# A change to a kernel

A Trainium2 kernel in raw Bass. Each change is traced through the code before it is run; then its result is given, and at the end why.

## The inputs

From the reference program:

~~~python
D_MODEL = 1024
BATCH = 1
SEQ = 1024
DEPTH = 1
DEC_BATCH = 8
DEC_SEQ = 8
PAST_LEN = 8192
PAGE_SIZE = 128
EPS = 1e-6
CONV_W = 4
LRU_WIDTH = D_MODEL
LRU_BLOCKS = 16
LRU_BLOCK = LRU_WIDTH // LRU_BLOCKS
LRU_C = 8.0
GLA_HEADS = 4
GLA_DK = D_MODEL // (2 * GLA_HEADS)
GLA_DV = D_MODEL // GLA_HEADS
GLA_RANK = 16
GLA_TAU = 16.0
GLA_CHUNK = 64
SSD_HEADS = 16
SSD_HEADDIM = D_MODEL // SSD_HEADS
SSD_WIDTH = SSD_HEADS * SSD_HEADDIM
SSD_GROUPS = 2
SSD_STATE = 64
SSD_CHUNK = 64
SSD_CONV_CH = SSD_WIDTH + 2 * SSD_GROUPS * SSD_STATE
MEM_TOKENS = 256
XA_HEADS = 4
XA_HD = D_MODEL // XA_HEADS
D_FF = 256 * (-(-(8 * D_MODEL) // (3 * 256)))
N_BRANCH = 3
IN_SIZES = (LRU_WIDTH, LRU_WIDTH,
            GLA_HEADS * GLA_DK, GLA_HEADS * GLA_DK, GLA_HEADS * GLA_DV, GLA_HEADS * GLA_DV, GLA_RANK,
            SSD_WIDTH, SSD_CONV_CH, SSD_HEADS,
            N_BRANCH * D_MODEL)
N_IN = sum(IN_SIZES)
kernel_name = 'hybrid_lru_gla_ssd_decoder_step'
~~~

The reference program's inputs, by name, type and shape:

~~~text
x_prompt: float32 [1, 1024, 1024]
x_sample: float32 [8, 8, 1024]
mem_prompt: float32 [1, 256, 1024]
state_lru_h: float32 [1, 8, 1024]
state_lru_conv: float32 [1, 8, 3, 1024]
state_gla_S: float32 [1, 8, 4, 128, 256]
state_ssd_h: float32 [1, 8, 16, 64, 64]
state_ssd_conv: float32 [1, 8, 3, 1280]
cache_mem_k: float32 [1, 8, 256, 4, 256]
cache_mem_v: float32 [1, 8, 256, 4, 256]
norm_mix: float32 [1, 1024]
w_in: float32 [1, 1024, 10528]
lru_conv_w: float32 [1, 4, 1024]
lru_conv_b: float32 [1, 1024]
lru_wa: float32 [1, 16, 64, 64]
lru_ba: float32 [1, 1024]
lru_wx: float32 [1, 16, 64, 64]
lru_bx: float32 [1, 1024]
lru_lambda: float32 [1, 1024]
w_lru_out: float32 [1, 1024, 1024]
gla_w_alpha: float32 [1, 16, 512]
gla_b_alpha: float32 [1, 512]
gla_norm: float32 [1, 256]
w_gla_out: float32 [1, 1024, 1024]
ssd_conv_w: float32 [1, 4, 1280]
ssd_conv_b: float32 [1, 1280]
ssd_dt_bias: float32 [1, 16]
ssd_a_log: float32 [1, 16]
ssd_d: float32 [1, 16]
ssd_norm: float32 [1, 1024]
w_ssd_out: float32 [1, 1024, 1024]
w_mix_out: float32 [1, 1024, 1024]
norm_xattn: float32 [1, 1024]
norm_mem: float32 [1, 1024]
w_xq: float32 [1, 1024, 1024]
w_xk: float32 [1, 1024, 1024]
w_xv: float32 [1, 1024, 1024]
w_xo: float32 [1, 1024, 1024]
norm_ffn: float32 [1, 1024]
w_ffn_gate: float32 [1, 1024, 2816]
w_ffn_up: float32 [1, 1024, 2816]
w_ffn_down: float32 [1, 2816, 1024]
norm_final: float32 [1024]
~~~

## The kernel

This version passes the check below. Parts that the changes do not touch are left out, as marked.

~~~python
from contextlib import ExitStack
import concourse.bass as bass
from concourse import mybir
F32 = mybir.dt.float32
F32R = mybir.dt.float32r
ALU = mybir.AluOpType
ACT = mybir.ActivationFunctionType
AX_X = mybir.AxisListType.X
P = 128
D = 1024
DT = D // P
LP = 1024
NB = 8
LS = 8
TS = NB * LS
T = LP + TS
TT = LP // P
# ... lines 18 to 21 left out
GH, DK, DV, GCH = 4, 128, 256, 64
# ... lines 23 to 26 left out
XH, XD = 4, 256
# ... lines 28 to 36 left out
GELU_C = 0.7978845608028654
# ... lines 38 to 48 left out
R_NMIX, R_NX, R_NFFN, R_NFIN, R_NMEM, R_NSSD, R_GLA, NROW = 40, 41, 42, 43, 44, 45, 46, 47
Q_CONV, Q_CW, Q_CB, QROW = 0, 24, 28, 29
def gap_parts(b, tiles, gaps):
    parts, steps = {}, 3 * DT
    todo = [(t, g) for t in tiles for g in range(len(GROUPS))]
    at = 0
    for gap, n in gaps:
        parts[gap] = []
        while n:
            m = min(n, steps - at)
            parts[gap].append((f"og{b}_{todo[0][0]}", *todo[0], at, at + m))
            at, n = at + m, n - m
            if at == steps:
                at = 0
                todo.pop(0)
    assert not todo and at == 0
    return parts
GAPS = {}
for _h in range(GH):
# ... lines 68 to 74 stand in the diff
    for _c in range(TT + 1):
        OWN_BANK |= {f"go{_h}_{_c}:0": _c % 2, f"go{_h}_{_c}:1": 2, f"go{_h}_{_c}:2": 3}
for _q in range(2 * TT):
    OWN_BANK |= {f"sy{_q}:{_i}": _i for _i in range(3)}
for _b in range(NB):
    OWN_BANK |= {f"si{_b}": _b % 2, f"ub{_b}": 2 + _b % 2, f"uc{_b}": 4}
OWN_BANK |= {f"xt{_c}:{_i}": 2 * (_c % 2) + _i for _c in range(TT + 1) for _i in range(2)}
# ... lines 82 to 88 stand in the diff
OWN_BANK |= {f"og1_{_t}:{_g}": 4 + (_t * len(GROUPS) + _g) % 2 for _t in range(DT) for _g in range(len(GROUPS))}
GAPS |= gap_parts(2, range(DT), [(("q", -1, 0), 72)] + [(("q", _q, _i), 12) for _q in range(2 * TT) for _i in range(2)]
                  + [(("s", _b), 12 if _b in (-1, 0, 1, 3, 4, 6) else 0) for _b in range(-1, NB)]
                  + [(("s", NB), 24), (("s", NB + 1), 24)])
OWN_BANK |= {f"yt{_c}:{_a}": 2 * (_c % 3) + _a for _c in range(TT + 1) for _a in range(2)}
def plan():
    w, jobs = [], []
    def memory(behind):
        if behind in MEM_JOB:
            kind, t = MEM_JOB[behind]
            use([("x" + kind[1], t * P)], f"{kind}{t}", n=1)
    def gap(key):
        for name, t, g, first, end in GAPS[key]:
            if first == 0:
                jobs.append(f"{name}:{g}")
            if first == 0 and g == 0:
                w.append(("in", C_GATE + int(name[2]) * D + t * P, f"{name}:2"))
# ... lines 106 to 142 left out
    for h in range(GH):
        banks(f"ga{h}")
        use([("in", C_Q + h * P)], f"gq{h}")
        use([("in", C_K + h * P)], f"gk{h}")
        for v in range(2):
            use([("in", C_R + h * DV + v * P)], f"gr{h}_{v}")
        use([("in", C_V + h * DV), ("in", C_V + h * DV + P)], f"gv{h}", n=5)
        banks(f"gt{h}")
        jobs.append(f"go{h}_0:1")
        gap((h, 0))
        jobs.append(f"go{h}_0:2")
        for c in range(TT):
            if c:
                gap((h, c))
            if c + 1 < TT:
                jobs.append(f"go{h}_{c + 1}:2")
            jobs.extend([f"go{h}_{c}:0", f"go{h}_{c + 1}:1"])
        for p in range(NB // 2):
# ... lines 161 to 166 stand in the diff
    out_jobs(1, "gla_out")
    jobs.append("dtt")
    for t in range(CT):
        use([("in", C_XBC + t * P)], f"sx{t}")
        if t:
            banks(f"st{t - 1}")
    for t in range(DT):
        use([("in", C_Z + t * P)], f"sz{t}")
        banks(f"zt{t - 1}" if t else "qt")
    banks(f"zt{DT - 1}")
    gap(("q", -1, 0))
    for q in range(2 * TT):
        banks(f"sy{q}", 2 + q % 2)
        gap(("q", q, 0))
        gap(("q", q, 1))
    jobs.extend(["si0", "po"])
    gap(("s", -1))
    q = 2 * TT
    for b in range(NB):
        jobs.extend([f"ub{b}"] + ([f"si{b + 1}"] if b + 1 < NB else [f"sy{q}:0", f"sy{q + 1}:0"]) + [f"uc{b}"])
        gap(("s", b))
    for i in range(2):
        gap(("s", NB + i))
# ... lines 190 to 244 left out
for _name in JOBS:
    _bank = OWN_BANK.get(_name, _turn)
    if _name not in OWN_BANK:
        _turn = (_turn + 1) % RING
    JOB[_name] = (_bank, _uses[_bank])
# ... lines 250 to 256 left out
def build(nc, ins, outs):
    I, O = ins, outs
    ctx = ExitStack()
    with ctx:
# ... lines 261 to 265 left out
        NPQ = -(-CT * QROW // 8) * 8
# ... lines 267 to 271 left out
        HALF = 4 * DT * T
# ... lines 273 to 276 left out
        YA = at("YA", [P, 2 * DT, T], F32, 2 * HALF)
# ... lines 278 to 310 left out
        PV = sb("PV", [P, DT, NROW])
        SMALL = 4 * HALF + 8 * SLOTS * DT * P
        PQ = at("PQ", [P, CT, QROW], F32, SMALL)
        SC = at("SC", [P, DT, 3], F32, SMALL + 4 * NPQ)
# ... lines 315 to 317 left out
        NSC = sb("NSC", [P, DT])
        LAM = sb("LAM", [P, 4, DT])
        EPSC = sb("EPSC", [P, 1])
        ST = sb("ST", [P, 48])
        def wk(i, n=WT, off=0):
            return WK[:, i * WT + off:i * WT + off + n]
# ... lines 324 to 427 left out
            if s < 3:
                return (Wf[:, s, i] for i in range(2))
            return (Wh[:, (W_UNITS + s) % SLOTS, KH * i:KH * i + KH] for i in range(2))
        def raw(u, i):
            return Wr[:, (W_UNITS + 2 * u + i) % SLOTS]
        def weights_in(eng, u, i):
            n = W_UNITS + 2 * u + i
            eng.wait_ge(w_loaded[n % SLOTS], 16 * (n // SLOTS + 1))
        def staged(c):
            return (X[:, KH + 2:KH + 4], X[:, 0:2])[c % 2]
        x_mid = nc.dram_tensor("x_mid", (DT, P, T), F32, kind="Internal").ap()
        f_scr = nc.dram_tensor("f_scr", (FT, P, T), F32, kind="Internal").ap()
        NSUM, NSQ = DT + 1, DT + 2
        SUM_GROUPS = [(0, 512), (512, 512), (1024, 64)]
        def XC(t):
# ... lines 443 to 448 stand in the diff
        merged = nc.dram_tensor("merged", (3, DT, P, T), F32, kind="Internal").ap()
        gates = nc.dram_tensor("gates", (2, DT, P, T), F32, kind="Internal").ap()
        def stage(t):
            return YA[:, 2 * DT - 2 + t % 2] if t < 2 * (GH - 1) else wk(3)[:, 0:T]
        dt_scr = nc.dram_tensor("dt_scr", (SH, T), F32, kind="Internal").ap()
        cum_scr = nc.dram_tensor("cum_scr", (TT + 1, SH, P), F32, kind="Internal").ap()
        x_scr = nc.dram_tensor("x_scr", ((TT + 1) * P, D), F32, kind="Internal").ap()
        z_scr = nc.dram_tensor("z_scr", ((TT + 1) * P, D), F32, kind="Internal").ap()
        ps_ready = [sem(f"ps_ready{i}") for i in range(RING)]
        ps_free = [sem(f"ps_free{i}") for i in range(RING)]
        w_loaded = [sem(f"w_loaded{i}") for i in range(SLOTS)]
        w_split = sem("w_split")
        w_hi = sem("w_hi")
        masks = sem("masks")
# ... lines 463 to 484 left out
        def branch_done(eng, b):
            if b == 0:
                eng.wait_ge(S("y_lo"), DT)
            elif b == 1:
                eng.wait_ge(S("gy_lo"), GH)
# ... lines 490 to 511 left out
        def S(name):
            if name not in sems:
                sems[name] = sem(name)
            return sems[name]
        LATE = {"wx2": ("l0", 2 * DT),
                "si_mm": ("l0_free", DT),
# ... lines 518 to 541 left out
        def _(sp):
# ... lines 543 to 549 left out
            def first_vectors():
# ... lines 551 to 564 left out
                sp.dma_start(wk(0)[R_GLA:R_GLA + 1, 0:GH * DK], I["gla_b_alpha"]).then_inc(packs, 16)
                sp.dma_start(wk(0)[R_GLA:R_GLA + 1, GH * DK:GH * DK + DV], I["gla_norm"]).then_inc(packs, 16)
# ... lines 567 to 571 left out
            def gate_blocks():
                for i, name in enumerate(("lru_wa", "lru_wx")):
                    blocks = I[name][0].rearrange("(t two) i j -> two i t j", two=2)
                    for h in range(2):
                        col = 64 * (i if h == 0 else 1 - i)
                        sp.dma_start(YA[64 * h:64 * h + 64, DT:2 * DT, col:col + 64],
# ... lines 578 to 652 left out
        def _(pool):
            chain = [0]
            def link(ins):
                chain[0] += 1
                ins.then_inc(masks, 1)
                pool.wait_ge(masks, chain[0])
            def select(tile, compare, pattern, base, cm, fill=0.0):
                link(pool.affine_select(out=tile, in_=tile, pattern=pattern, compare_op=compare, fill=fill,
# ... lines 661 to 773 left out
        def _(pe):
# ... lines 775 to 800 left out
            def fill(gap):
                for name, t, g, first, end in GAPS[gap]:
                    w = FIRST_W["in", C_GATE + int(name[2]) * D + t * P]
                    t0, n = GROUPS[g]
                    if first == 0:
                        pe.wait_ge(w_split, w + 1)
                        free_bank(pe, f"{name}:{g}")
                    for s in range(first, end):
                        L, R = ((Wh, Hh), (Wh, Hl), (Wl, Hh))[s % 3]
                        mm = pe.matmul(bank(f"{name}:{g}")[:, 0:n], L[:, w % SLOTS, s // 3, :], R[:, s // 3, t0:t0 + n],
                                       start=(s == 0), stop=(s == 3 * DT - 1), skip_group_check=True)
                    if end == 3 * DT:
                        done(mm, f"{name}:{g}")
# ... lines 814 to 848 left out
            def project_tokens(name, w, Ah=Hh, Al=Hl):
                pe.wait_ge(w_split, w + 2)
                slots = slice(w % SLOTS, w % SLOTS + 2) if w % SLOTS < SLOTS - 1 else slice(0, SLOTS, SLOTS - 1)
                for c in range(TT + 1):
# ... lines 853 to 855 left out
                    for k in range(DT):
                        for i, (A, W) in enumerate(((Ah, Wh), (Al, Wh), (Ah, Wl))):
                            mm = pe.matmul(bank(f"{name}:{c // 2}")[0:n, (c % 2) * 256:(c % 2) * 256 + 256]
                                           .rearrange("p (a m) -> p a m", a=2),
                                           A[:, k, c * P:c * P + n], W[:, slots, k, :],
# ... lines 861 to 873 left out
            def head_gates(t):
                if t:
                    pe.wait_ge(S("l0_free"), t)
                for g, (t0, n) in enumerate(GROUPS):
                    for h in range(2):
# ... lines 879 to 883 left out
                        mm = pe.matmul(out[:, 0:n], YA[rows, DT + t, 0:P], XC(t)[rows, t0:t0 + n], start=True, stop=True)
# ... lines 885 to 951 left out
            pe.wait_ge(S("cb"), DT)
# ... lines 953 to 962 left out
            def log_gates(h):
                read(pe, "low:2")
                pe.wait_ge(S(f"wal{h % 2}"), 48 * (h // 2 + 1))
                for g, (t0, n) in enumerate(GROUPS):
                    rows = slice(32 * g, 32 * g + 16)
                    free_bank(pe, f"ga{h}:{g}")
                    done(pe.matmul(bank(f"ga{h}:{g}")[:, 0:n], CB[rows].rearrange("p k c -> p (k c)")[:, h % 2 * P:h % 2 * P + P],
                                   wk(3)[rows, t0:t0 + n], start=True, stop=True), f"ga{h}:{g}")
            def turn_last(h):
# ... lines 972 to 974 left out
                for v in range(2):
                    mm = turn(PM[:, 1, v * P:v * P + TS], YA[0:TS, 2 * h + 1, 256 + v * P:256 + (v + 1) * P], TS)
                mm.then_inc(S("ot"), 1)
            log_gates(0)
            for h in range(GH):
                A = [YA[:, i] for i in (2 * h, 2 * h + 1, DT + 2 * h, DT + 2 * h + 1)]
                pe.wait_ge(w_split, FIRST_W["in", C_Q + h * P] + 1)
                for g in range(len(GROUPS)):
                    project_group(f"gq{h}", FIRST_W["in", C_Q + h * P], g, Hh, Hl)
                    if h and g == 0:
                        turn_last(h - 1)
                project(f"gk{h}", FIRST_W["in", C_K + h * P], Hh, Hl)
# ... lines 987 to 991 left out
                turn_tile(f"gt{h}", A[0])
                att = lambda c: A[1][:, c % 2 * P:c % 2 * P + P]
                on = lambda c: A[1][:, 256 + c % 2 * DV:256 + (c % 2 + 1) * DV]
                St = lambda e: A[2 + e % 4 // 2][:, (e % 2 + e % 4 // 2 * 2) * DV:(e % 2 + e % 4 // 2 * 2 + 1) * DV]
                QZ = A[2][:, 512:1024].rearrange("p (b t) -> p b t", b=NB)
                KEm = A[0][0:TS, 0:D].rearrange("p (b d) -> p b d", b=NB)
                Sb = lambda b: (A[3][:, 0:DV], A[3][:, DV:2 * DV], A[1][:, 768:1024], A[2][:, DV:2 * DV])[b % 4]
# ... lines 999 to 1022 left out
                fill((h, 0))
# ... lines 1024 to 1026 left out
                for c in range(TT):
                    name = f"go{h}_{c}"
                    if c:
                        fill((h, c))
# ... lines 1031 to 1051 left out
                for p in range(NB // 2):
                    fill((h, TT, p))
# ... lines 1054 to 1062 left out
                            done(mm, f"{name}:2")
                    if p == 0:
                        read(pe, f"{name}:1")
                        free_bank(pe, f"{name}:0")
                        pe.matmul(bank(f"{name}:0")[0:n, 0:DV], att(c)[0:n, 0:n], V[0:n, c, :], start=True, stop=False,
                                  skip_group_check=True)
                    for b in (2 * p, 2 * p + 1):
                        gla_state_in(pe, h, b)
                        mm = pe.matmul(bank(f"{name}:0")[0:n, 0:DV], QZ[:, b, :], Sb(b), start=False,
                                       stop=(b == NB - 1), skip_group_check=True)
                        if b < NB - 1:
                            mm.then_inc(S("sb_int"), 1)
                        else:
                            done(mm, f"{name}:0")
                    if p == 1:
# ... lines 1078 to 1083 stand in the diff
            out_jobs(1, "gla_out")
            bT, cT = wk(0), wk(1)
            b_tok = wk(2).rearrange("p (c n) -> p c n", c=TT + 1)
            pe.wait_ge(S("dt_in"), 112)
            free_bank(pe, "dtt")
            for c in range(TT + 1):
                n = P if c < TT else TS
                mm = turn(bank("dtt")[0:n, c * SH:(c + 1) * SH], wk(6)[0:SH, c * P:c * P + n], SH)
            done(mm, "dtt")
            for t in range(CT):
                project(f"sx{t}", FIRST_W["in", C_XBC + t * P], Hh, Hl)
                if t:
                    pe.wait_ge(S("s_act"), t)
                    turn_tile(f"st{t - 1}", wk(4) if t - 1 < DT else bT)
            for t in range(DT + 1):
# ... lines 1099 to 1179 left out
            fill(("q", -1, 0))
            for q in range(2 * TT):
# ... lines 1182 to 1186 left out
                fill(("q", q, 0))
                fill(("q", q, 1))
# ... lines 1189 to 1202 left out
            fill(("s", -1))
            for b in range(NB):
# ... lines 1205 to 1234 left out
                fill(("s", b))
            q = 2 * TT
            fill(("s", NB))
            turn_y(q)
            turn_y(q + 1)
            fill(("s", NB + 1))
# ... lines 1241 to 1487 left out
        def _(act):
            chain = [0]
            def link(ins):
                chain[0] += 1
                ins.then_inc(act_chain, 1)
                act.wait_ge(act_chain, chain[0])
            def sync_chain():
                act.wait_ge(act_chain, chain[0])
            def all_groups(name, dst, func, bias=0.0, scale=1.0):
                for g, (t0, n) in enumerate(GROUPS):
                    ready(act, f"{name}:{g}")
                    freed(act.activation(dst[:, t0:t0 + n], bank(f"{name}:{g}")[:, 0:n], func, bias=bias, scale=scale),
# ... lines 1500 to 1505 left out
            def copy_gates_by_group(gap):
                for name, t, g, first, end in GAPS[gap]:
# ... lines 1508 to 1517 left out
            def copy_gates(gap):
                for name, t, g, first, end in GAPS[gap]:
                    if end < 3 * DT:
                        continue
                    t0, n = GROUPS[g]
                    if g == 0 and t >= 2:
                        gate_stored(act, 1, t - 2 if t < 2 * GH - 1 else t - 1)
                    ready(act, f"{name}:{g}")
                    freed(act.activation(stage(t)[:, t0:t0 + n], bank(f"{name}:{g}")[:, 0:n], ACT.Copy), f"{name}:{g}")
                    if g == 2:
                        for i in range(3):
                            read(act, f"{name}:{i}")
                        act.dma_start(gates[0, t], stage(t)).then_inc(S(f"m_put{t % 2}"), 16)
# ... lines 1531 to 1539 left out
            def out_jobs(b):
# ... lines 1541 to 1556 left out
                def memory_root():
                    act.wait_ge(S("mem_in"), 16)
                    for i in range(2):
                        link(act.activation(KVh[:, DT - 1, 0:D], MR[:, i], ACT.Square, accum_out=ST[:, 30 + i:31 + i]))
                    act.activation(ST[:, 30:32], ST[:, 30:32], ACT.Sqrt, bias=EPSC[:], scale=1.0 / D)\
                        .then_inc(S("act_step"), 1)
                if b > 0:
# ... lines 1564 to 1570 left out
                    for t in range(DT):
                        act.wait_ge(S(f"m_get{t % 2}"), 32 * ((b - 1) * DT // 2 + t // 2 + 1))
                        act.activation(wk(t % 2)[:, 0:T], wk(t % 2)[:, 0:T], ACT.Tanh, scale=0.5).then_inc(S("og_th"), 1)
# ... lines 1574 to 1584 left out
                for t in range(DT if b == 0 else 0):
# ... lines 1586 to 1589 left out
                    if t + 1 < DT:
                        all_groups(f"og{b}_{t + 1}", wk(t % 2), ACT.Tanh, scale=0.5)
# ... lines 1592 to 1611 left out
            def roots_x(c):
                n = P if c < TT else TS
                act.wait_ge(S(f"x_in{c % 3}"), 16 * (c // 3 + 1))
                link(act.activation(YA[0:n, 0, 0:D], XS(c)[0:n], ACT.Square, accum_out=ST[0:n, c:c + 1]))
                if c == 0:
                    act.wait_ge(S("dve_step"), STEP["eps"])
                act.activation(ST[0:n, c:c + 1], ST[0:n, c:c + 1], ACT.Sqrt, bias=EPSC[0:n],
# ... lines 1619 to 1628 left out
            act.activation(LAM[:, 0], LAM[:, 0], ACT.Exp, scale=-1.0).then_inc(S("act_step"), 1)
            xin = WK[:, 0:HIST + LP + NB * (HIST + LS)]
            xin_p = xin[:, 0:HIST + LP]
            xin_s = xin[:, HIST + LP:].rearrange("p (b c) -> p b c", b=NB)
            def copy_lx(t):
                name = f"lx{t}"
                if t:
                    act.wait_ge(S("conv"), t)
                else:
                    read(act, f"xt{TT}:1")
                for g, (t0, n) in enumerate(GROUPS):
                    np_ = min(n, LP - t0)
                    ready(act, f"{name}:{g}")
                    ins = act.activation(xin_p[:, HIST + t0:HIST + t0 + np_], bank(f"{name}:{g}")[:, 0:np_], ACT.Copy)
                    if g < 2:
                        freed(ins, f"{name}:{g}")
                ins = act.activation(xin_s[:, :, HIST:], bank(f"{name}:2")[:, LP - 768:T - 768]
                                     .rearrange("p (b l) -> p b l", b=NB), ACT.Copy)
# ... lines 1647 to 1659 stand in the diff
                for g, (t0, n) in enumerate(GROUPS):
                    for h in range(2):
                        rows = slice(64 * h, 64 * h + 64)
                        if g:
                            ready(act, f"l{'ab'[h]}{t}:{g}")
                        else:
                            act.wait_ge(S("l0"), 2 * t + h + 1)
                        src = bank(f"l{'ab'[h]}{t}:{g}") if g else PM[:, h]
# ... lines 1668 to 1679 stand in the diff
                        src = bank(f"l{'ab'[h]}{t}:{g}") if g else PM[:, h]
                        ins = act.activation(wk(4)[rows, t0:t0 + n], src[other, 0:n], ACT.Tanh, bias=SC[other, t, 2:3],
# ... lines 1682 to 1690 stand in the diff
                    if t + 1 == DT - 1:
                        act.wait_ge(S("conv"), DT)
# ... lines 1693 to 1699 stand in the diff
                ready(act, f"low:{g}")
                act.activation(wk(3)[0:80, t0:t0 + n], bank(f"low:{g}")[0:80, 0:n], ACT.Copy)
                freed(act.activation(wk(7)[96:112, t0:t0 + n], bank(f"low:{g}")[96:112, 0:n], ACT.Copy), f"low:{g}")
            for g in range(3):
                read(act, f"low:{g}")
            act.dma_start(dt_scr, wk(7)[96:112, 0:T]).then_inc(S("dt_put"), 16)
            for a in range(2):
                ready(act, f"lt:{a}")
                freed(act.activation(wk(2)[0:36, 512 * a:512 * a + 512], bank(f"lt:{a}")[0:36], ACT.Copy), f"lt:{a}")
            for a in range(2):
                read(act, f"lt:{a}")
            store(O["p_lru_conv"][0, 0], wk(2)[0:3, 0:D])
            store(O["s_lru_conv"][0].rearrange("b k f -> (b k) f"), wk(2)[3:27, 0:D])
            store(O["p_lru_h"][0:1, 0, :], wk(2)[27:28, 0:D])
            store(O["s_lru_h"][0], wk(2)[28:36, 0:D])
            def load_alpha(h):
                if h >= 2:
                    ready(act, f"ga{h - 2}:2")
# ... lines 1718 to 1730 left out
            def log_gates(h):
                name = f"ga{h}"
                A0, A1 = YA[:, 2 * h], YA[:, 2 * h + 1]
                act.wait_ge(S("dve_step"), STEP["nb"])
                for g, (t0, n) in enumerate(GROUPS):
                    ready(act, f"{name}:{g}")
                    act.activation(A0[:, t0:t0 + n], bank(f"{name}:{g}")[:, 0:n], ACT.Abs,
                                   bias=PV[:, h, R_GLA:R_GLA + 1])
                    freed(act.activation(A1[:, t0:t0 + n], bank(f"{name}:{g}")[:, 0:n], ACT.Relu,
                                         bias=LAM[:, 3, h:h + 1], scale=-1.0), f"{name}:{g}")
                for g in range(3):
                    read(act, f"{name}:{g}")
                link(act.activation(A0, A0, ACT.Exp, scale=-1.0))
                act.activation(A0, A0, ACT.Ln, bias=1.0).then_inc(S("gl_ln"), 1)
            log_gates(0)
            for h in range(GH):
                A = [YA[:, i] for i in (2 * h, 2 * h + 1, DT + 2 * h, DT + 2 * h + 1)]
                on = lambda c: A[1][:, 256 + c % 2 * DV:256 + (c % 2 + 1) * DV]
                St = lambda e: A[2 + e % 4 // 2][:, (e % 2 + e % 4 // 2 * 2) * DV:(e % 2 + e % 4 // 2 * 2 + 1) * DV]
                Sb = lambda b: (A[3][:, 0:DV], A[3][:, DV:2 * DV], A[1][:, 768:1024], A[2][:, DV:2 * DV])[b % 4]
                So = lambda b: A[3][:, 512 + b % 2 * DV:512 + (b % 2 + 1) * DV]
                act.wait_ge(S("gl_cum"), h + 1)
                if h == GH - 1:
                    for t in range(2 * h - 2, 2 * h):
                        gate_stored(act, 1, t)
                act.activation(A[2], A[1], ACT.Exp, scale=-1.0 / 16)
                act.activation(A[3], A[1], ACT.Exp, scale=1.0 / 16).then_inc(S("gl_exp"), 1)
                act.wait_ge(S("gl_d"), h + 1)
                act.activation(A[0], A[0], ACT.Exp, scale=-1.0 / 16).then_inc(S("gl_ed"), 1)
                if h:
                    act.wait_ge(S("gy_lo"), h)
                for v in range(2):
                    for g, (t0, n) in enumerate(GROUPS):
                        ready(act, f"gr{h}_{v}:{g}")
                        act.activation(RS[v][:, t0:t0 + n], bank(f"gr{h}_{v}:{g}")[:, 0:n], ACT.Tanh, scale=0.5)\
                            .then_inc(S("gr_th"), 1)
                read(act, f"gk{h}:2")
# ... lines 1768 to 1785 left out
                if h + 2 < GH:
                    load_alpha(h + 2)
                for c in range(TT + 1):
# ... lines 1789 to 1791 left out
                    if c < TT:
                        copy_gates((h, c))
                    else:
                        read(act, f"go{h}_{TT - 2}:2")
                        act.dma_start(Sb(3), I["state_gla_S"][0, 3, h]).then_inc(S("sb_in3"), 16)
                        read(act, f"go{h}_{TT - 1}:2")
                        act.dma_start(O["p_gla_S"][0, 0, h], St(2 * TT)).then_inc(S("gs_put"), 16)
                        for b in range(NB):
                            if b % 2 == 0:
                                copy_gates((h, TT, b // 2))
                            act.wait_ge(S("s_upd"), 16 * h + TT + b + 1)
                            act.dma_start(O["s_gla_S"][0, b, h], So(b)).then_inc(S(f"sb_put{b % 2}"), 16)
                            if b + 4 < NB:
                                act.wait_ge(S("sb_int"), h * 7 + b + 1)
                                act.dma_start(Sb(b), I["state_gla_S"][0, b + 4, h]).then_inc(S(f"sb_in{b % 4}"), 16)
                    ready(act, f"{name}:0")
                    if q >= 2:
                        act.wait_ge(S("ot"), q - 1)
                    st = ST[0:n, 24 + q % 2:25 + q % 2]
                    link(act.activation(on(c)[0:n], bank(f"{name}:0")[0:n, 0:DV], ACT.Square, accum_out=st))
                    act.activation(st, st, ACT.Sqrt, bias=EPSC[0:n], scale=1.0 / DV).then_inc(S("g_std"), 1)
                if h + 1 < GH:
                    log_gates(h + 1)
                act.wait_ge(S("ymul"), (h + 1) * (TT + 1))
                act.wait_ge(S("gs_put"), 16 * (h + 1))
                for i in range(2):
                    act.wait_ge(S(f"sb_put{i}"), 16 * 4 * (h + 1))
                for v in range(2):
                    act.activation(Yh[:, 2 * h + v], RS[v], ACT.Copy).then_inc(S("gy_hi"), 1)
            copy_gates((GH - 1, TT, NB))
            copy_gates((GH - 1, TT, NB + 1))
            branch_done(act, 1)
            act.dma_start(wk(6)[0:SH, 0:T], dt_scr).then_inc(S("dt_in"), 16)
            act.dma_start(DTB, I["ssd_dt_bias"].broadcast_to([P, SH])).then_inc(S("dt_in"), 16)
            act.dma_start(ALOG, I["ssd_a_log"].broadcast_to([P, SH])).then_inc(S("dt_in"), 16)
            act.dma_start(DBC, I["ssd_d"].broadcast_to([P, SH])).then_inc(S("dt_in"), 16)
            out_jobs(1)
            DT0, DT1 = wk(7, 144, 288), wk(7, 144, 432)
            act.wait_ge(S("dve_step"), STEP["dt_raw"])
            act.activation(DT1, DTK[:, 0].rearrange("p c h -> p (c h)"), ACT.Relu)
            act.activation(ALOG, ALOG, ACT.Exp)
            link(act.activation(DT0, DTK[:, 0].rearrange("p c h -> p (c h)"), ACT.Abs))
            act.activation(DT0, DT0, ACT.Exp, scale=-1.0).then_inc(S("act_step"), 1)
# ... lines 1835 to 1866 left out
            for t in range(CT):
# ... lines 1868 to 1881 left out
                act.activation(wk(5)[:, 0:T], wk(4)[:, 0:T], ACT.Tanh, scale=0.5).then_inc(S("s_th"), 1)
# ... lines 1883 to 1895 left out
            for t in range(DT):
# ... lines 1897 to 1899 left out
                for g, (t0, n) in enumerate(GROUPS):
                    ready(act, f"{name}:{g}")
                    act.activation(wk(3 + t % 2)[:, t0:t0 + n], bank(f"{name}:{g}")[:, 0:n], ACT.Tanh, scale=0.5)\
# ... lines 1903 to 1951 left out
            def exp_sums(c):
# ... lines 1953 to 1956 left out
                act.activation(EC(c)[0:n], PM[0:n, 0, 0:32], ACT.Exp)
                if c < TT:
                    for g in range(2):
                        ins = act.activation(EL(c)[64 * g:64 * g + 64, 0:8], PM[64 * g:64 * g + 64, 0, 32 + 8 * g:40 + 8 * g],
                                             ACT.Exp)
                else:
                    ins = act.activation(EL(c), PM[:, 0, 32:32 + m], ACT.Exp)
                ins.then_inc(S("sc_exp"), 1)
            def exp_decays(q, part=None):
# ... lines 1966 to 1969 left out
                for h in range(8) if part is None else range(4 * part, 4 * part + 4):
                    ins = act.activation(RM(q)[:, h], RM(q)[:, h], ACT.Relu, scale=-1.0,
                                         bias=CJ(c)[0:n, 8 * g + h:8 * g + h + 1])
# ... lines 1973 to 1975 left out
                act.activation(RM(q), RM(q), ACT.Exp, scale=-1.0).then_inc(S("decay"), 1)
            def roots_y(q):
# ... lines 1978 to 1980 left out
                link(act.activation(YT[0:n, 0:512], YZ(q), ACT.Square, scale=0.5, accum_out=st))
                act.activation(st, st, ACT.Sqrt, bias=EPSC[0:n], scale=1.0 / 512).then_inc(S("y_std"), 1)
# ... lines 1983 to 2077 left out
            def square(i, k):
                if k >= 3:
                    act.wait_ge(S("nrm_sum"), NSUM * i + k - 2)
                if k < DT - 1:
                    act.activation(wk(4 + k % 2)[:, 0:T] if k else SQ[i], X[:, k], ACT.Square).then_inc(S("nrm_sq"), 1)
                    return
                for t0, n in GROUPS:
                    act.activation(wk(4 + k % 2)[:, t0:t0 + n], X[:, k, t0:t0 + n], ACT.Square).then_inc(S("nrm_sq"), 1)
            def roots(i):
                for part, (t0, n) in enumerate(SUM_GROUPS):
                    act.wait_ge(S("nrm_mm"), 3 * i + part + 1)
                    act.activation(SQ[i][:, t0:t0 + n], PM[:, part % 2, 0:n], ACT.Sqrt, bias=EPSC[:], scale=1.0 / D)\
# ... lines 2090 to 2127 left out
            act.activation(ST[:, 16:17], EPSC[:], ACT.Exp)
# ... lines 2129 to 2131 left out
            def probs(c):
# ... lines 2133 to 2137 left out
                for h in range(XH):
                    ins = act.activation(Pr(c)[0:n, h * M:(h + 1) * M],
                                         bank(f"{name}:{h // 2}")[0:n, h % 2 * M:(h % 2 + 1) * M], ACT.Exp, bias=ST[0:n, 32 + 4 * (c % 2) + h:33 + 4 * (c % 2) + h],
# ... lines 2141 to 2170 left out
            def sample_probs(j):
# ... lines 2172 to 2174 left out
                for i in range(2):
                    col = 4 * (j % 2) + i
                    ins = act.activation(Ps[:, i * M:(i + 1) * M], PM[:, j % 2, i * M:(i + 1) * M], ACT.Exp,
                                         bias=ST[:, col:col + 1], scale=XD ** -0.5,
# ... lines 2179 to 2219 left out
            for p, t in enumerate(XO_ORDER):
# ... lines 2221 to 2227 left out
                if p < DT - 1:
                    act.activation(square_of(p), X[:, t], ACT.Square).then_inc(S("nrm_sq"), 1)
# ... lines 2230 to 2247 left out
            def tanh_gate(j, i):
# ... lines 2249 to 2253 left out
                act.activation(FTH, result(2 * j)[:, i], ACT.Tanh, scale=0.5).then_inc(S("f_th"), 1)
# ... lines 2255 to 2273 left out
            act.activation(square_of(DT - 1), X[:, DT - 1], ACT.Square).then_inc(S("nrm_sq"), 1)
# ... lines 2275 to 2301 left out
            for c in range(TT + 1):
# ... lines 2303 to 2306 left out
                link(act.activation(wk(4 + c % 2)[0:n, 0:D].rearrange("p (a f) -> p a f", a=2), turned(c), ACT.Square,
                                    accum_out=st))
                act.activation(st, st, ACT.Sqrt, bias=EPSC[0:n], scale=1.0 / D).then_inc(S("nrm_std"), 1)
            act.wait_ge(stored, 16 * n_stores[0])
        @block.vector
        def _(dve):
            chain = [0]
            def link(ins):
                chain[0] += 1
                ins.then_inc(dve_chain, 1)
                dve.wait_ge(dve_chain, chain[0])
            def stt(out, in0, scalar, in1, op0, op1):
                return dve.scalar_tensor_tensor(out=out, in0=in0, scalar=scalar, in1=in1, op0=op0, op1=op1)
# ... lines 2320 to 2338 left out
            def out_jobs(b):
                if b == 2:
                    scale_memory()
                for t in range(DT):
                    th = wk((t if b else t + 1) % 2)
                    for g, (t0, n) in enumerate(GROUPS):
# ... lines 2345 to 2350 left out
                        freed(stt(th[:, t0:t0 + n], th[:, t0:t0 + n], 1.0, bank(name)[:, 0:n], ADD, MUL), name)
# ... lines 2352 to 2357 left out
                    else:
                        dve.wait_ge(S(f"m_get{t % 2}"), 32 * ((b - 1) * DT // 2 + t // 2 + 1))
                        stt(wk(4 + t % 2)[:, 0:T], th[:, 0:T], 0.5, wk(2 + t % 2)[:, 0:T], MUL, ADD)\
# ... lines 2361 to 2371 left out
            def conv(xin_p, xin_s, dst, taps, bias, hist, tail):
                link(dve.tensor_copy(xin_s[:, :, 0:HIST], hist))
                for out, src in ((dst[:, 0:LP], lambda k: xin_p[:, k:k + LP]),
                                 (seqs(dst), lambda k: xin_s[:, :, k:k + LS])):
                    link(dve.tensor_scalar(out, src(0), taps[0], bias, MUL, ADD))
                    for k in range(1, CW):
                        link(stt(out, src(k), taps[k], out, MUL, ADD))
# ... lines 2379 to 2383 left out
            dve.memset(YA[:, DT:2 * DT, 0:2 * P], 0.0).then_inc(packs_zero, 1)
            def scale_x(c):
# ... lines 2386 to 2392 left out
                stt(wk(5 + c % 2)[0:n, 0:D], XS(c)[0:n], ST[0:n, c:c + 1], GAIN[0:n], MUL, MUL).then_inc(S("x_scaled"), 1)
# ... lines 2394 to 2416 left out
            def atanh_of(e, s, s2, p):
                link(dve.tensor_scalar(s, e, 2.0, None, ADD))
                link(dve.reciprocal(s, s))
                link(dve.tensor_tensor(s, s, e, MUL))
                link(dve.tensor_tensor(s2, s, s, MUL))
                link(dve.tensor_scalar(p, s2, 1.0 / 15, None, MUL))
                for m in (13, 11, 9, 7, 5, 3):
                    link(stt(p, p, 1.0 / m, s2, ADD, MUL))
                link(stt(s, p, 1.0, s, ADD, MUL))
            dve.wait_ge(S("act_step"), STEP["lam_exp"])
            atanh_of(LAM[:, 0], LAM[:, 2], LAM[:, 3], NSC[:])
            link(stt(NSC[:], LAM[:, 2], 2.0, LAM[:, 1], MUL, ADD))
            link(dve.tensor_scalar(SC[:, :, 0], NSC[:], 4.0, None, MUL))
            link(dve.tensor_scalar(NSC[:], NSC[:], -4.0, None, MUL))
            dve.tensor_scalar(SC[:, :, 1:3], PV[:, :, R_BA:R_BX + 1], 0.5, None, MUL).then_inc(S("dve_step"), 1)
            xin = WK[:, 0:HIST + LP + NB * (HIST + LS)]
# ... lines 2433 to 2439 stand in the diff
                conv(xin_p, xin_s, XC(t), [PV[:, t, R_CW + k:R_CW + k + 1] for k in range(CW)],
                     PV[:, t, R_CB:R_CB + 1], PV[:, t, R_CONV:R_CONV + NB * HIST].rearrange("p (b k) -> p b k", b=NB),
                     CB[:, t]).then_inc(S("conv"), 1)
            conv_lx(0)
            def y_low(t):
                dve.wait_ge(S("y"), t + 1)
                dve.wait_ge(S("y_hi"), t + 1)
                dve.tensor_tensor(Yl[:, t], GB(t), Yh[:, t].bitcast(F32), SUB).then_inc(S("y_lo"), 1)
# ... lines 2448 to 2454 stand in the diff
                    y_low(t - 1)
                dve.wait_ge(S("a"), t + 1)
                stt(TZ, U, 1.0, TZ, ADD, MUL).then_inc(S("u_var"), 1)
                dve.wait_ge(S("l0_free"), t + 1)
                link(stt(TI, TI, 1.0, XC(t), ADD, MUL))
                dve.wait_ge(S("u_mult"), t + 1)
                link(dve.tensor_tensor(TI, TI, TZ, MUL))
                h0 = PV[:, t, R_H0:R_H0 + NB]
                link(dve.tensor_tensor(LAM[:, 0], seqs(A)[:, :, 0], h0, MUL))
                link(dve.tensor_tensor(seqs(TI)[:, :, 0], seqs(TI)[:, :, 0], LAM[:, 0], ADD))
# ... lines 2465 to 2472 stand in the diff
            out_jobs(0)
            V = WK[:, 6 * WT:8 * WT].rearrange("p (c v) -> p c v", c=TT + 1)
            KEt = wk(1).rearrange("p (c d) -> p c d", c=TT + 1)
            QT, KT = wk(0)[:, 0:T], wk(4)[:, 0:T]
            RS = [wk(2)[:, 0:T], wk(5)[:, 0:T]]
            RS2 = WK[:, 2 * WT:8 * WT].rearrange("p (a w) -> p a w", a=2)
            dve.tensor_scalar(LAM[:, 3, 0:GH], PV[:, 0:GH, R_GLA], -1.0, None, MUL).then_inc(S("dve_step"), 1)
            def chunks(ap, size):
                return ap.rearrange("p (a c) -> p a c", c=size)
            def sum_gates(h):
                A0, A1 = YA[:, 2 * h], YA[:, 2 * h + 1]
                dve.wait_ge(S("gl_ln"), h + 1)
                link(dve.tensor_tensor(A0, A0, A1, ADD))
                dve.tensor_tensor_scan(A1, rmask, A0, 0.0, MUL, ADD).then_inc(S("gl_cum"), 1)
                dve.wait_ge(S("gl_cum"), h + 1)
# ... lines 2488 to 2493 left out
            for h in range(GH):
                A = [YA[:, i] for i in (2 * h, 2 * h + 1, DT + 2 * h, DT + 2 * h + 1)]
                att = lambda c: A[1][:, c % 2 * P:c % 2 * P + P]
                on = lambda c: A[1][:, 256 + c % 2 * DV:256 + (c % 2 + 1) * DV]
                St = lambda e: A[2 + e % 4 // 2][:, (e % 2 + e % 4 // 2 * 2) * DV:(e % 2 + e % 4 // 2 * 2 + 1) * DV]
                QZ = A[2][:, 512:1024].rearrange("p (b t) -> p b t", b=NB)
                KEm = A[0][0:TS, 0:D].rearrange("p (b d) -> p b d", b=NB)
                Sb = lambda b: (A[3][:, 0:DV], A[3][:, DV:2 * DV], A[1][:, 768:1024], A[2][:, DV:2 * DV])[b % 4]
                So = lambda b: A[3][:, 512 + b % 2 * DV:512 + (b % 2 + 1) * DV]
                dve.wait_ge(S("gl_exp"), h + 1)
                dve.tensor_copy(ST[:, 0:16], chunks(A[2][:, 0:LP], GCH)[:, :, GCH - 1])
                link(dve.tensor_copy(ST[:, 16:24], seqs(A[2])[:, :, LS - 1]))
                for g, (t0, n) in enumerate(GROUPS):
                    name = f"gq{h}:{g}"
                    ready(dve, name)
                    freed(stt(QT[:, t0:t0 + n], bank(name)[:, 0:n], DK ** -0.5, A[2][:, t0:t0 + n], MUL, MUL), name)
                for g in range(3):
                    read(dve, f"gq{h}:{g}")
                dve.wait_ge(S("gl_ed"), h + 1)
                for g, (t0, n) in enumerate(GROUPS):
                    name = f"gk{h}:{g}"
                    ready(dve, name)
                    link(dve.tensor_tensor(KT[:, t0:t0 + n], bank(name)[:, 0:n], A[3][:, t0:t0 + n], MUL))
                    freed(dve.tensor_tensor(A[0][:, t0:t0 + n], bank(name)[:, 0:n], A[0][:, t0:t0 + n], MUL), name)
                for g in range(3):
                    read(dve, f"gk{h}:{g}")
# ... lines 2520 to 2522 left out
                for v in range(2):
                    for g, (t0, n) in enumerate(GROUPS):
                        name = f"gr{h}_{v}:{g}"
                        dve.wait_ge(S("gr_th"), 3 * (2 * h + v) + g + 1)
                        freed(stt(RS[v][:, t0:t0 + n], RS[v][:, t0:t0 + n], 1.0, bank(name)[:, 0:n], ADD, MUL), name)
# ... lines 2528 to 2555 left out
                def updates(c):
                    name = f"go{h}_{c}:2"
                    dve.wait_ge(S("ds"), h * 15 + c + 1)
                    stt(St(2 * c + 1), St(2 * c), ST[:, 2 * c:2 * c + 1], PM[:, 0, 0:256], MUL, ADD)\
# ... lines 2560 to 2564 left out
                    freed(stt(St(2 * c + 2), St(2 * c + 1), ST[:, 2 * c + 1:2 * c + 2], bank(name)[:, 0:256],
# ... lines 2566 to 2581 left out
                for b in range(NB):
# ... lines 2583 to 2589 left out
                    stt(So(b), Sb(b), ST[:, 16 + b:17 + b], PM[:, 0, 0:256] if b % 2 == 0 else bank(f"{name}:2")[:, 0:256],
# ... lines 2591 to 2595 left out
                if h + 1 < GH:
# ... lines 2597 to 2616 left out
            link(stt(dt, tl[2], 2.0, tl[1], MUL, ADD))
# ... lines 2618 to 2627 left out
            for t in range(CT):
# ... lines 2629 to 2637 left out
                ins = stt(wk(4)[:, 0:T], wk(5)[:, 0:T], 1.0, wk(4)[:, 0:T], ADD, MUL)
# ... lines 2639 to 2642 left out
            for t in range(DT):
                zt = wk(3 + t % 2)
                for g, (t0, n) in enumerate(GROUPS):
                    name = f"sz{t}:{g}"
                    dve.wait_ge(S("z_th"), 3 * t + g + 1)
                    freed(stt(zt[:, t0:t0 + n], zt[:, t0:t0 + n], 1.0, bank(name)[:, 0:n], ADD, MUL), name)
# ... lines 2649 to 2705 left out
            def split_y(q):
# ... lines 2707 to 2710 left out
                for k in range(4 * g, 4 * g + 4):
                    ins = stt(Yl[:, k, cols], PM[:, y_bank(q), k % 4 * P:k % 4 * P + n], PV[:, k, R_NSSD:R_NSSD + 1],
# ... lines 2713 to 2795 left out
            def lo_scaled(i, k, row):
                dve.wait_ge(S("nrm_hi"), DT * i + k + 1)
                stt(Hl[:, k], X[:, k], PV[:, k, row:row + 1], Hh[:, k].bitcast(F32), MUL, SUB).then_inc(S("nrm_lo"), 1)
# ... lines 2799 to 2863 left out
            def sample_outputs(j):
                name = f"sw{j}:0"
                dve.wait_ge(S("so_hi"), j + 1)
                for i in range(2):
                    b = 2 * j + i
                    hi, lo = (A[:, :, LP + LS * b:LP + LS * b + LS].rearrange("p (h k) t -> p h k t", h=XH)
                              for A in (Hh, Hl))
# ... lines 2871 to 2918 left out
            def factor_lo(name, k, src, scale=None):
# ... lines 2920 to 2924 left out
                else:
                    ins = stt(lo[:, k], src, scale, hi[:, k].bitcast(F32), MUL, SUB)
# ... lines 2927 to 2938 left out
            def second_sum(k):
                factor_lo("A12", k, X[:, KH + k, 0:TH], weight(KH + k))
                made(stt(T2r(k), X[:, KH + k, TH:T], weight(KH + k), X[:, k, 0:TH], MUL, SUB))
            def last_sums(k):
                dve.wait_ge(S("x_put1"), 16 * (k + 1))
                dve.wait_ge(S("nrm_sq"), NSQ + 2 * k + 2)
                made(stt(X[:, k, TH:T], X[:, KH + k, TH:T], weight(KH + k), X[:, k, TH:T], MUL, SUB))
                made(stt(X[:, KH + k, 0:TH], X[:, KH + k, 0:TH], weight(KH + k), T2r(k), MUL, SUB))
# ... lines 2947 to 2991 left out
            def feature_step(j, i, step):
# ... lines 2993 to 2997 left out
                elif step == 1:
                    dve.wait_ge(S("f_th"), q + 1)
                    stt(z, FTH, 1.0, z, ADD, MUL).then_inc(S_late("f_b"), 1)
                elif step == 2:
                    wait_late(dve, "f_b", q + 1)
                    link(stt(z, z, 0.5, up, MUL, MUL))
# ... lines 3004 to 3077 left out
            def scale_result(c):
# ... lines 3079 to 3082 left out
                for a in range(2):
                    name = f"yt{c}:{a}"
                    freed(stt(Out(c)[:, 512 * a:512 * a + 512], bank(name)[0:n], st, GAIN_OUT[0:n, 512 * a:512 * a + 512],
# ... lines 3086 to 3089 left out
_OUTS = [("y_prompt", (1, LP, D)), ("y_sample", (NB, LS, D)), ("p_lru_h", (1, 1, D)), ("p_lru_conv", (1, 1, HIST, D)),
         ("p_gla_S", (1, 1, GH, DK, DV)), ("p_ssd_h", (1, 1, SH, HD, NS)), ("p_ssd_conv", (1, 1, HIST, SCC)),
         ("p_mem_k", (1, 1, M, XH, XD)), ("p_mem_v", (1, 1, M, XH, XD)), ("s_lru_h", (1, NB, D)),
         ("s_lru_conv", (1, NB, HIST, D)), ("s_gla_S", (1, NB, GH, DK, DV)), ("s_ssd_h", (1, NB, SH, HD, NS)),
# ... lines 3094 to 3106 left out
    ins = {name: nc.dram_tensor(f"in_{name}", arrays[f"in_{name}"].shape, F32, kind="ExternalInput").ap()
           for name in _INS}
# ... lines 3109 to 3112 left out
~~~

## The check

Each version is built for the chip and then run in the instruction-level simulator with its race detector on. The run must end, and the outputs must be finite and agree with the reference within bounds. A version can fail by a data race, a semaphore race, a deadlock, NaN or inf, wrong values, a read of memory that it has not written, or a refusal by the build. The simulator fills memory that was never written with NaN and refuses most reads of bytes that still belong to an earlier tile. The race detector takes semaphore waits and drains, with what follows from them, as order. Queue order serves between TensorE's matmuls and transposes, except in the row-tile case below; on another engine it does not order a compute instruction's write after an earlier compute instruction's read, whatever the distance. It also counts as data races, when nothing orders them, two engines on one PSUM bank and 32-partition quadrant, reads included; two matmuls from different row tiles of one tiling mode into one bank and quadrant; and two Pool instructions in which different Q7 cores both read or both write the same 16 partitions, the cores being counted from each operand's start partition. A wait on an engine's compute instruction covers its earlier compute instructions. Most reads of SBUF or PSUM bytes last written under another tensor's name are refused, padding included.

## Change 1, to the kernel above

~~~diff
--- before.py
+++ after.py
@@ -68,7 +68,8 @@
     _end = 32 if _h == GH - 1 else 0
     GAPS |= gap_parts(1, (2 * _h, 2 * _h + 1),
                       [((_h, c), 10) for c in range(TT)]
-                      + [((_h, TT, p), 16 - 2 * _end // NB) for p in range(NB // 2)]
+                      + [((_h, TT, p), 16 - 2 * _end // NB - (6 if p == 3 and _h < GH - 1 else 0)) for p in range(NB // 2)]
+                      + [((_h, "ga"), 6 if _h < GH - 1 else 0)]
                       + [((_h, TT, NB), _end // 2), ((_h, TT, NB + 1), _end - _end // 2)])
 OWN_BANK = {}
 for _h in range(GH):
@@ -82,7 +83,7 @@
 OWN_BANK |= {"pk0": 4, "pk1": 5, "lx0:0": 4, "lg0:0": 5}
 FIRST_GAPS = {4: ("lx0", 0, 12), 5: ("lx0", 12, 24), 6: ("lg0", 0, 12), 7: ("lg0", 12, 24)}
 OWN_BANK |= {f"{_name}{_h}:{_g}": _banks[_g] for _h in range(1, GH) for _g in range(len(GROUPS))
-             for _name, _banks in (("ga", (1, 2, 4)), ("gq", (3, 5, 0)), ("gk", (4, 1, 2) if _h == 2 else (1, 2, 4)))}
+             for _name, _banks in (("ga", (1, 2, 4)), ("gq", (0, 3, 5)), ("gk", (1, 2, 4)))}
 OWN_BANK |= {"po": 4, f"sy{2 * TT}:0": 0, f"sy{2 * TT + 1}:0": 1}
 OWN_BANK |= {f"og2_{_t}:{_g}": (4 + (_t + _g + 1) % 2 if _t < 6 else 5) if _t else _g
              for _t in range(DT) for _g in range(len(GROUPS))}
@@ -161,6 +162,7 @@
             gap((h, TT, p))
             if p == 0:
                 jobs.extend([f"go{h}_{TT}:2", f"go{h}_{TT}:0"])
+        gap((h, "ga"))
         if h == GH - 1:
             gap((h, TT, NB))
             gap((h, TT, NB + 1))
@@ -443,6 +445,8 @@
             return wk(1)[:, 0:T] if t % 2 == 0 else YA[:, min(t + 2, DT - 1)]
         def GB(t):
             return wk(5)[:, 0:T] if t % 2 == 0 else YA[:, t + 1] if t + 1 < DT else wk(0)[:, 0:T]
+        def GP(t):
+            return YA[:, t] if t % 2 and t < DT - 1 else wk(6)[:, 0:T]
         def x_rows(c):
             return I["x_prompt"][0, c * P:(c + 1) * P] if c < TT else I["x_sample"].rearrange("b l f -> (b l) f")
         GAIN = wk(7, D)
@@ -1078,6 +1082,7 @@
                         turn_o(TT - 1)
                 if h + 1 < GH:
                     log_gates(h + 1)
+                fill((h, "ga"))
             fill((GH - 1, TT, NB))
             turn_last(GH - 1)
             fill((GH - 1, TT, NB + 1))
@@ -1647,13 +1652,16 @@
                 freed(ins, f"{name}:2")
             copy_lx(0)
             all_groups("lg0", GB(0), ACT.Copy)
+            def gelu_square(t):
+                act.activation(GP(t), GB(t), ACT.Square, scale=0.044715 ** 0.5).then_inc(S("g_sq"), 1)
+            gelu_square(0)
             for t in range(DT):
-                act.activation(wk(6)[:, 0:T], GB(t), ACT.Square, scale=0.044715 ** 0.5).then_inc(S("g_sq"), 1)
                 if t + 1 < DT:
                     copy_lx(t + 1)
                 else:
                     all_groups("og0_0", wk(1), ACT.Tanh, scale=0.5)
                 if t:
+                    act.wait_ge(S("y"), t)
                     act.activation(Yh[:, t - 1], GB(t - 1), ACT.Copy).then_inc(S("y_hi"), 1)
                 if t == 0:
                     act.wait_ge(S("dve_step"), STEP["sc"])
@@ -1668,12 +1676,7 @@
                         ins = act.activation(wk(2)[rows, t0:t0 + n], src[rows, 0:n], ACT.Tanh, bias=SC[rows, t, 1:2],
                                              scale=0.5)
                 link(ins)
-                link(act.activation(wk(3)[:, 0:T], wk(2)[:, 0:T], ACT.Tanh, bias=SC[:, t, 0:1], scale=SC[:, t, 0:1]))
-                link(act.activation(wk(2)[:, 0:T], wk(2)[:, 0:T], ACT.Exp, bias=NSC[:, t:t + 1], scale=NSC[:, t:t + 1]))
-                if t:
-                    act.wait_ge(S("cb"), t)
-                act.activation(wk(7)[:, 0:T], wk(2)[:, 0:T], ACT.Square).then_inc(S("a"), 1)
-                for g in (1, 2, 0):
+                def li_gate(g):
                     t0, n = GROUPS[g]
                     for h in range(2):
                         rows, other = slice(64 * h, 64 * h + 64), slice(64 - 64 * h, 128 - 64 * h)
@@ -1682,9 +1685,15 @@
                                              scale=0.5)
                         if g:
                             freed(ins, f"l{'ab'[h]}{t}:{g}")
-                ins.then_inc(S("l0_free"), 1)
-                act.wait_ge(S("g_inner"), t + 1)
-                act.activation(wk(6)[:, 0:T], wk(6)[:, 0:T], ACT.Tanh, scale=GELU_C).then_inc(S("g_tanh"), 1)
+                    return ins
+                li_gate(1)
+                link(act.activation(wk(3)[:, 0:T], wk(2)[:, 0:T], ACT.Tanh, bias=SC[:, t, 0:1], scale=SC[:, t, 0:1]))
+                link(act.activation(wk(2)[:, 0:T], wk(2)[:, 0:T], ACT.Exp, bias=NSC[:, t:t + 1], scale=NSC[:, t:t + 1]))
+                if t:
+                    act.wait_ge(S("cb"), t)
+                act.activation(wk(7)[:, 0:T], wk(2)[:, 0:T], ACT.Square).then_inc(S("a"), 1)
+                li_gate(2)
+                li_gate(0).then_inc(S("l0_free"), 1)
                 act.wait_ge(S("u_var"), t + 1)
                 act.activation(wk(3)[:, 0:T], wk(3)[:, 0:T], ACT.Sqrt, scale=0.25).then_inc(S("u_mult"), 1)
                 if t + 1 < DT:
@@ -1693,7 +1702,14 @@
                     if t:
                         act.wait_ge(S("y_lo"), t)
                     all_groups(f"lg{t + 1}", GB(t + 1), ACT.Copy)
-                act.wait_ge(S("y"), t + 1)
+                    if t + 1 < DT - 1:
+                        gelu_square(t + 1)
+                act.wait_ge(S("g_inner"), t + 1)
+                act.activation(GP(t), GP(t), ACT.Tanh, scale=GELU_C).then_inc(S("g_tanh"), 1)
+                if t + 1 == DT - 1:
+                    act.wait_ge(S("y"), DT - 1)
+                    gelu_square(DT - 1)
+            act.wait_ge(S("y"), DT)
             act.activation(Yh[:, DT - 1], GB(DT - 1), ACT.Copy).then_inc(S("y_hi"), 1)
             branch_done(act, 0)
             for g, (t0, n) in enumerate(GROUPS):
@@ -2433,7 +2449,7 @@
             xin_p = xin[:, 0:HIST + LP]
             xin_s = xin[:, HIST + LP:].rearrange("p (b c) -> p b c", b=NB)
             link(dve.memset(xin_p[:, 0:HIST], 0.0))
-            A, TZ, TI, GP, U = (wk(i)[:, 0:T] for i in (2, 3, 4, 6, 7))
+            A, TZ, TI, U = (wk(i)[:, 0:T] for i in (2, 3, 4, 7))
             def conv_lx(t):
                 for g in range(3):
                     read(dve, f"lx{t}:{g}")
@@ -2448,7 +2464,7 @@
             for t in range(DT):
                 G = GB(t)
                 dve.wait_ge(S("g_sq"), t + 1)
-                stt(GP, GP, 1.0, G, ADD, MUL).then_inc(S("g_inner"), 1)
+                stt(GP(t), GP(t), 1.0, G, ADD, MUL).then_inc(S("g_inner"), 1)
                 if t + 1 < DT:
                     conv_lx(t + 1)
                 if t:
@@ -2465,8 +2481,8 @@
                 link(dve.memset(seqs(A)[:, :, 0:1], 0.0))
                 link(dve.tensor_tensor_scan(U, A, TI, 0.0, MUL, ADD))
                 dve.wait_ge(S("g_tanh"), t + 1)
-                link(stt(GP, GP, 1.0, G, ADD, MUL))
-                stt(G, GP, 0.5, U, MUL, MUL).then_inc(S("y"), 1)
+                link(stt(GP(t), GP(t), 1.0, G, ADD, MUL))
+                stt(G, GP(t), 0.5, U, MUL, MUL).then_inc(S("y"), 1)
                 dve.tensor_copy(CB[:, t, 27:28], U[:, LP - 1:LP])
                 dve.tensor_copy(CB[:, t, 28:36], seqs(U)[:, :, LS - 1]).then_inc(S("cb"), 1)
             y_low(DT - 1)
~~~

### Trace

**Step 1. The hunks in order.**
- `GAPS`: for `_h < 3` the part `(_h, TT, 3)` loses 6 steps and a new key `(_h, "ga")` gets 6; for `_h = 3` it gets 0.
- `OWN_BANK`: `gq` becomes banks (0, 3, 5) and `gk` becomes (1, 2, 4) for every `_h >= 1`.
- `plan`: `gap((h, "ga"))` comes after the pair loop.
- New `GP(t)`: `YA[:, t]` for t = 1, 3, 5, else `wk(6)`.
- TensorE: `fill((h, "ga"))` after `log_gates(h + 1)`.
- ScalarE, LRU: `gelu_square`, a moved `y` wait, `li_gate(1)` moved ahead of the `cb` wait, a later `g_tanh`.
- VectorE: `GP` becomes `GP(t)` in three statements.

**Step 2. Are the gap totals still complete?** `gap_parts(1, (2h, 2h+1), ...)` has 2 tiles × 3 groups × 24 steps = 144. For h < 3, `_end` = 0, so the gaps are 8×10 + 16 + 16 + 16 + 10 + 6 = 144. For h = 3, `_end` = 32 and the gaps are 80 + 4×8 + 0 + 16 + 16 = 144. `assert not todo and at == 0` holds.

**Step 3. Does every moved `GP` write wait for its old readers?**
- GP(2) is `wk(6)`, squared on ScalarE at t = 1. GP(0) was last read by the `y` statement of t = 0, and `act.wait_ge(S("y"), t)` at t = 1 covers it.
- GP(4), at t = 3, has `y` >= 3. GP(6), at t = 5, has `y` >= 5. GP(7) follows `act.wait_ge(S("y"), DT - 1)`, that is `y` >= 7, which closes on GP(6).
- GP(3) = `YA[:, 3]` was XC(1). It is written at t = 2 after `u_var` >= 3, which VectorE raises after the linked XC(1) read of t = 1. TensorE's reads of XC(1) ended before ScalarE read their banks.
- GP(5) = `YA[:, 5]` was XC(3) and is written at t = 4 after `u_var` >= 5: the same reasoning.
- GP(1) = `YA[:, 1]` collides with none of the printed XC, GB or GP tiles of that phase; the GB tiles are `YA` 2, 4 and 6. Earlier users of `YA[:, 1]` in left-out lines cannot be seen.

**Step 4. Does the moved `y` wait leave an unordered write?** At iteration t ScalarE writes `wk(2)`, `wk(3)` and now `wk(4)` after `y` >= t. VectorE's `link(dve.tensor_tensor_scan(U, A, TI, ...))`, the last read of A and TI, comes before that `y`, so `li_gate(1)` before `cb` is ordered. `wk(7)` is U, and its write still follows `cb` >= t. `copy_lx(t + 1)` now precedes the `y` wait, but it has its own `conv` wait. At t = 7, `og0_0` writes `wk(1)`, last XC(6): `y` >= 7 was waited at the end of t = 6. No race on these lines.

**Step 5. Can the later `g_tanh` make a cycle?** ScalarE at t needs `g_inner` t+1. VectorE raises this at the top of its iteration t after `g_sq` t+1, which ScalarE gave one iteration earlier (for t = 7 at the end of t = 6, after `g_tanh` 7). VectorE's `y_low(t - 1)` needs `y_hi` t, given after `y` >= t, which belongs to VectorE's iteration t-1. Each edge points backward. At t = 6 the wait for `y` 7 follows the tanh that VectorE needs. `l0_free` sits on the last `li_gate(0)` instruction, so a wait on it covers groups 1 and 2 as well. Nothing stops here.

**Step 6. Who consumes the steps moved to `(h, "ga")`?** For h = 0 the units of 24 are og1_0:0, og1_0:1, og1_0:2, og1_1:0, og1_1:1, og1_1:2. Steps 0–79 fall in the chunk gaps. Then p = 0 takes 80–95, p = 1 takes 96–111, p = 2 takes 112–127 and p = 3 takes 128–137. The last unit, og1_1:2, covers 120–143. So p = 2 does its steps 0–7, p = 3 does 8–17, and `(0, "ga")` does 18–23.

On TensorE, `fill((0, "ga"))` has `end == 3 * DT`, so `done(mm, "og1_1:2")` fires there.

On ScalarE the consumer is `copy_gates(gap)`, which has `if end < 3 * DT: continue`. The call `copy_gates((h, TT, b // 2))` at b = 6 sees the p = 3 part with end = 18 and skips it. In the old version that part ended at 24 and was copied. Is there a `copy_gates((h, "ga"))`? After the pair loop the printed ScalarE code runs `log_gates(h + 1)`, then the `ymul`, `gs_put` and `sb_put` waits, then the `Yh` copies. The only later calls are `copy_gates((GH - 1, TT, NB))` and `(GH - 1, TT, NB + 1)`. The diff adds no ScalarE line naming "ga", and a left-out line naming that key would have found no such entry in the passing `GAPS`. VectorE's `out_jobs` for b > 0 takes its gate from the staged path, through `m_get`.

So og1_1:2 is produced and neither `ready`, nor `freed`, nor stored. The same holds for og1_3:2 and og1_5:2.

**Step 7. What waits on that missing release?** `OWN_BANK["og1_1:2"]` = 4 + (1·3 + 2) % 2 = bank 5. `log_gates(1)` uses `ga1` in banks 1, 2 and 4 and has already issued. Head 1 then projects `gq1`: group 0 in bank 0, group 1 in bank 3, group 2 in bank 5. In `JOB` each name carries its bank and that bank's use count; og1_1:2 was listed when its first step was planned, before `gq1:2`. The body of `free_bank` is left out, but its printed pairing with `freed` over `ps_free[bank]` requires earlier uses to be released. The one release of og1_1:2 would be the `freed(...)` inside `copy_gates`, never issued. TensorE therefore stops at `gq1:2`, and VectorE stops at `ready(dve, "gq1:2")`.

**Step 8. Is there a second chain with the same loss?** `act.dma_start(gates[0, t], stage(t)).then_inc(S(f"m_put{t % 2}"), 16)` runs only at g == 2, so tile 1 is never stored and `m_put1` stays short. A later `gate_stored(act, 1, 1)` for t = 3 would wait on that store. This second stop comes behind the first.

**Step 9. Do the bank changes offer an earlier fault?** `gk1` reuses `ga1`'s banks 1, 2 and 4; ScalarE frees those in `log_gates(1)`, which needs only `ga1` itself. `gq1:0` in bank 0 and `gq1:1` in bank 3 follow `go0` uses, freed in part by left-out consumers. `ga1:2` in bank 4 follows og1_1:1, whose unit 96–119 ends in p = 2 and is copied there. No earlier stop is seen.

**Step 10. Weighing.** The LRU reordering closes on its `y`, `u_var` and `cb` waits, apart from the unseen history of `YA[:, 1]`. The moved gate steps have a producer and no consumer, on every schedule. The forecast is a hang in the GLA phase at head 1, with TensorE waiting for bank 5.

Verdict before the run: it deadlocks (chance of passing: 4 in 100).

### Result

The version deadlocked.

~~~text
DeadlockException: Deadlock detected!
simulate(): machine quiescent with 59 timeline(s) still parked — deadlock:
  core 0 I-224: parked on SemWait { wait: SyncWait { sync_type: semaphore, id: 105, ant_name: Some("ps_ready5"), wait_mode: sem_ge_imm, wait_value: Some(31), wait_reg: None }, receive_overhead_ns: 0 }
  core 0 I-22924: parked on SemWait { wait: SyncWait { sync_type: semaphore, id: 104, ant_name: Some("ps_ready4"), wait_mode: sem_ge_imm, wait_value: Some(33), wait_reg: None }, receive_overhead_ns: 8 }
  core 0 I-26346: parked on SemWait { wait: SyncWait { sync_type: semaphore, id: 105, ant_name: Some("ps_ready5"), wait_mode: sem_ge_imm, wait_value: Some(31), wait_reg: None }, receive_overhead_ns: 7 }
  core 0 I-6106: parked on SemWait { wait: SyncWait { sync_type: semaphore, id: 111, ant_name: Some("ps_free5"), wait_mode: sem_ge_imm, wait_value: Some(30), wait_reg: None }, receive_overhead_ns: 29 }
[cut]
~~~

## Trying a fix

Steps 6 and 7 found this: og1_1:2 is never released, so the wait for ps_free5 at 30 is likely TensorE before gq1:2, and the ps_ready5 waits at 31 are likely for gq1:2. The message is cut. ScalarE must copy the "ga" gap after log_gates(h + 1), TensorE's order.

~~~diff
--- before.py
+++ after.py
@@ -1829,4 +1829,5 @@
                 if h + 1 < GH:
                     log_gates(h + 1)
+                copy_gates((h, "ga"))
                 act.wait_ge(S("ymul"), (h + 1) * (TT + 1))
                 act.wait_ge(S("gs_put"), 16 * (h + 1))
~~~

The new call releases bank 5 and stores tiles 1, 3 and 5 through m_put1. It waits only for TensorE work issued before gq{h + 1}, so it closes no cycle; for head 3 the gap is empty. The existing gate_stored wait still protects YA[:, 15] before head 3 writes it. The remaining risk is a fault the hang hid: the unseen history of YA[:, 1], or a left-out line that depends on the old gq or gk banks. That risk is modest. Chance of passing: 86 in 100.

The patched version passed the check.

The pass confirms that the missing ScalarE call was what stopped the program; the patched version was not run on a chip. The patch cures the fault and keeps the whole change. `copy_gates` walks a part only if the plan lists it, so head 3's empty gap costs nothing, and the printed code shows no other place to mend. Which engine each parked wait belongs to was a guess at left-out lines. The moved `y` wait was not tested alone. The place after `log_gates(h + 1)` follows TensorE's order, but nothing printed shows that ScalarE must copy in that order; only the missing copy itself is shown to matter.

## Why change 1 failed

The rule comes from the code: every `done` on a bank needs its `freed` before the bank can be used again, and for these gate tiles `copy_gates` issues that only for the part whose `end` is `3 * DT`. Before the change the p = 3 part carried that end, and the pair loop copied it. A chip would hang too, since the Trainium skill's hang page lists unsatisfiable semaphore waits as a cause (not run).

The trace in hindsight. Steps 6 and 7 decided it, and they hold. Step 7 rested on the left-out bodies of `free_bank` and `freed`; the parked wait on `ps_free5` and the pass with the added call bear it out. Step 3 left the earlier users of `YA[:, 1]` open; the patched version keeps `GP(t)`, and the checker does not object. The second stop of step 8, the missing `gates[0, 1]` store, is absent from the patched version because the same added call performs it at g == 2.

To carry over. When a schedule table gains a new key that takes the tail of a split accumulation, check that every engine walking the table handles that key, above all the one that releases the bank only on the part ending at the last step.
